# A change to a kernel

A Trainium2 kernel in raw Bass. Each change is traced through the code before it is run; then its result is given, and at the end why.

## The inputs

From the reference program:

~~~python
D_MODEL = 1024
BATCH = 1
SEQ = 512
DEPTH = 2
N_MIXERS = 2
N_META = 16
EXPAND = 2
E_POOL = EXPAND * D_MODEL
POOL_WINDOWS = (2, 4, 8, 16)
N_POOL_GROUPS = len(POOL_WINDOWS)
POOL_GROUP_DIM = E_POOL // N_POOL_GROUPS
E_HGRN = EXPAND * D_MODEL
HGRN_HEAD_DIM = 128
N_HGRN_HEADS = E_HGRN // HGRN_HEAD_DIM
CHUNK = 64
PAD_FRONT = (-N_META) % CHUNK
N_POOL_LAYERS = (DEPTH + 1) // 2
N_HGRN_LAYERS = DEPTH // 2
EPS = 1e-6
N_Q_HEADS = 8
N_KV_HEADS = 2
HEAD_DIM = 64
ATTN_WIDTH = N_Q_HEADS * HEAD_DIM
KV_WIDTH = N_KV_HEADS * HEAD_DIM
WINDOW = 128
ATTN_BLOCK = 128
GMLP_GROUPS = 4
GMLP_GROUP_DIM = 128
GMLP_WIDTH = GMLP_GROUPS * GMLP_GROUP_DIM
CHUNK_2 = 128
SPLITS = (ATTN_WIDTH, KV_WIDTH, KV_WIDTH, ATTN_WIDTH,
          GMLP_WIDTH, GMLP_WIDTH, GMLP_WIDTH, D_MODEL, D_MODEL)
IN_WIDTH = sum(SPLITS)
ALPHA = (2 * DEPTH) ** 0.25
BETA = (8 * DEPTH) ** -0.25
LN_EPS = 1e-5
_drawn_inputs = setup_inputs
def setup_inputs(seed=0):
    out = dict(first_inputs(seed))
    for name, value in second_inputs(seed + 1).items():
        if name != "x":
            out[name + "_2"] = value
    return out
def setup_inputs(seed=0):
    import zlib
    import numpy as np
    out = dict(_drawn_inputs(seed))
    spreads = {}
    factors = {'b_in_2': 8.0,
     'attn_sinks_2': 200.0,
     'gmlp_ln_g_2': 53.878,
     'gmlp_ln_b_2': 50.789,
     'w_spatial_2': 3.029,
     'b_spatial_2': 53.983,
     'b_out_2': 2.807,
     'w_branch_attn_2': 4.01}
    for name, (base, spread) in spreads.items():
        noise = np.random.default_rng([zlib.crc32(name.encode()), seed]).standard_normal(out[name].shape)
        drawn = base * np.exp(spread * noise) if base else spread * noise
        out[name] = __import__('jax').numpy.asarray(drawn.astype(out[name].dtype))
    for name, factor in factors.items():
        out[name] = (out[name] * factor).astype(out[name].dtype)
    return out
~~~

## The kernel

This version passes the check below. Parts that the changes do not touch are left out, as marked.

~~~python
from contextlib import ExitStack
import concourse.bass as bass
from concourse import mybir
F32 = mybir.dt.float32
F32R = mybir.dt.float32r
I32 = mybir.dt.int32
ALU = mybir.AluOpType
ACT = mybir.ActivationFunctionType
AX_X = mybir.AxisListType.X
P = 128
D = 1024
KT = D // P
META = 16
SEQ = 512
T = META + SEQ
TH = T // 2
NG = 4
GT = 4
E = 2048
NH = E // P
CH = SEQ // P
LEVELS = 7
EPS = 1e-6
LN_EPS = 1e-5
DEPTH = 2
# ... lines 26 to 36 left out
NW0, NW1, FNW, PSC, ONW, LBA, LBB, N_V1 = 0, 8, 16, 24, 40, 56, 72, 88
# ... lines 38 to 56 left out
    for stage, count in (("q", 4), ("k", 1), ("v", 1), ("za", 4), ("u", 4)):
# ... lines 58 to 67 left out
A_PLAN = plan_a()
C_PLAN, C_PIECES, C_UNITS = plan_c()
A_ITERS, A_PIECES, A_UNITS = 2, 28, len(A_PLAN)
PAIR_UNITS = [("f", 0), ("f", 1), ("q", 0), ("q", 1), ("i", 0), ("i", 1), ("g", 0), ("g", 1)]
OUT_UNITS = 8
C_STEPS = C_UNITS + 2
PA, UA = 0, KT
PB, UB = PA + A_ITERS * A_PIECES, UA + A_ITERS * A_UNITS
B_PIECES, B_STEPS = 20, 24
PC, UC = PB + NG * B_PIECES, UB + NG * B_STEPS
def program(nc, a, out):
    with ExitStack() as ctx:
        def sb(name, shape, dt=F32, where=ctx):
            return where.enter_context(nc.sbuf_tensor(name, shape, dt))
        def sem(name):
            return ctx.enter_context(nc.semaphore(name))
        acc = [ctx.enter_context(nc.psum_tensor(f"acc{s}", [P, 2, 512], F32)) for s in range(2)]
        aux = ctx.enter_context(nc.psum_tensor("aux", [P, 2, 512], F32))
        aux2 = ctx.enter_context(nc.psum_tensor("aux2", [P, 2, 512], F32))
        h = sb("h", [P, KT, T])
        xhi = sb("xhi", [P, KT, T], F32R)
        xlo = sb("xlo", [P, KT, T], F32R)
# ... lines 90 to 93 left out
        vec1 = sb("vec1", [P, N_V1])
        vec2 = sb("vec2", [P, N_V2])
        ones_d = sb("ones_d", [P, P])
        sq = [sb(f"sq{s}", [P, T]) for s in range(2)]
        rstd = sb("rstd", [P, T])
        xn = [sb(f"xn{s}", [P, T]) for s in range(2)]
# ... lines 100 to 102 left out
        with ExitStack() as in_a:
            xt = sb("xt", [P, CH, D], where=in_a)
            mt = sb("mt", [META, D], where=in_a)
# ... lines 106 to 108 left out
            vpad = [sb(f"vpad{s}", [P, META + T], where=in_a) for s in range(2)]
# ... lines 110 to 113 left out
            sga = [sb(f"sga{s}", [P, T], where=in_a) for s in range(2)]
            ga = sb("ga", [P, GT, T], where=in_a)
# ... lines 116 to 119 left out
        with ExitStack() as in_b:
# ... lines 121 to 124 left out
            qb = heads("qb", [P, SEQ])
            ib = heads("ib", [P, T])
            gb = heads("gb", [P, SEQ])
            tb = [{m: sb(f"tb{m}_{x}", [P, T // m if m <= META else SEQ // m], where=in_b)
                   for m in (2, 4, 8, 16, 32, 64, 128)} for x in range(2)]
            sgb = [sb(f"sgb{x}", [P, T], where=in_b) for x in range(2)]
            snb = [sb(f"snb{x}", [P, T], where=in_b) for x in range(2)]
# ... lines 132 to 182 left out
        hi_ready, lo_ready, lin_done = sem("hi_ready"), sem("lo_ready"), sem("lin_done")
        acc_done = [sem(f"acc_done{s}") for s in range(2)]
        const_landed, x_landed = sem("const_landed"), sem("x_landed")
        c_landed, mask_landed = sem("c_landed"), sem("mask_landed")
        ones_ready, pads_ready = sem("ones_ready"), sem("pads_ready")
        vec_full, vec_ready = sem("vec_full"), sem("vec_ready")
        lb_step, lb_exp = sem("lb_step"), sem("lb_exp")
        sq_ready, sq_used, ms_ready = sem("sq_ready"), sem("sq_used"), sem("ms_ready")
        rstd_ready, xn_ready = sem("rstd_ready"), sem("xn_ready")
# ... lines 192 to 201 stand in the diff
        kv_full, st_ready = sem("kv_full"), sem("st_ready")
        o_full, o2_ready, on_ready = sem("o_full"), sem("o2_ready"), sem("on_ready")
        ot_turned, hm_ready, hr_ready = sem("ot_turned"), sem("hm_ready"), sem("hr_ready")
        zb_ready, zbhi_ready, zblo_ready = sem("zb_ready"), sem("zbhi_ready"), sem("zblo_ready")
# ... lines 206 to 209 left out
        asc_full, asc_ready, arow = sem("asc_full"), sem("asc_ready"), sem("arow")
        aexp, aprob = sem("aexp"), sem("aprob")
        apt_full, apt_ready, ao_full = sem("apt_full"), sem("apt_ready"), sem("ao_full")
        ya_ready, yahi_ready, yalo_ready = sem("ya_ready"), sem("yahi_ready"), sem("yalo_ready")
        vgb_ready, vgg_ready, vgn, vgr_ready = (sem("vgb_ready"), sem("vgg_ready"), sem("vgn"),
                                                sem("vgr_ready"))
        mix_full, yg_step = sem("mix_full"), sem("yg_step")
# ... lines 217 to 221 left out
        passed = {"sp": sem("passed_sp"), "pool": sem("passed_pool"), "dve": sem("passed_dve")}
# ... lines 223 to 234 left out
        def split_hi(act, kind, m, before, landed, freed):
            act.wait_ge(raw_landed[(m // 2) % RAW], landed)
            if freed is not None:
                act.wait_ge(lin_done, freed)
            act.activation(piece(whi, kind, m), raw_view(kind, m), ACT.Copy).then_inc(hi_ready, 1)
# ... lines 240 to 243 left out
        def landed_ab(before, m):
            return before * 4 + 16 * (m // 4 + 1)
# ... lines 246 to 249 left out
        def unit(pe, slot, kind, m, half, K, rhs, tokens, k_wait=None, mid=None):
# ... lines 251 to 253 left out
            for n, (bank, t0, w) in enumerate(parts):
# ... lines 255 to 261 left out
                if mid is not None and n == 0 and tokens == T:
                    mid()
            mm.then_inc(lin_done, 1)
        def of_x(k, t0, w):
            return xhi[:, k, t0:t0 + w], xlo[:, k, t0:t0 + w]
        def acc_all(slot):
# ... lines 268 to 289 stand in the diff
                                   start=(k == 0), stop=(k == KT - 1))
                mm.then_inc(sq_used, 1)
        def inverse_vector(dve, v, src, dst, eps, tokens):
            dve.tensor_scalar(dst, src, eps, None, ALU.add).then_inc(ms_ready, 1)
# ... lines 294 to 320 stand in the diff
        def h_after_out(step0, unit0):
            return lambda eng, k: eng.wait_ge(acc_done[k % 2], unit0 // 2 + k // 2 + 1)
        def q_after(pair, level, x):
            return pair * 2 * (LEVELS + 1) + 2 * level + x + 1
        def k_after(pair, level, x, blocks=False):
# ... lines 326 to 344 left out
        def b_tensor_step(pe, s, pair, par):
            for x in range(2):
                big, small = aux2[:, x, :], aux[:, x, :]
                if s == 0:
                    pe.wait_ge(on_ready, 1 + 2 * pair)
                    pe.wait_ge(zb_ready, 1 + 2 * pair)
                    for c in range(CH):
                        pe.transpose(big[:, P * c:P * c + P],
                                     ib[par][x][:, META + P * c:META + P * c + P], ident[:, :])
                    pe.transpose(small[0:META, 0:P], ib[par][x][:, 0:META], ident[:, :]).then_inc(vt_full, 1)
                elif s <= LEVELS + 1:
# ... lines 356 to 361 stand in the diff
                        if level > 1:
                            pe.wait_ge(k_step, k_after(pair, level - 1, x))
                        pe.wait_ge(sc_done, 16 * pair + 2 * (level - 1) + x + 1)
                    m = 2 ** (level - 1) if level else None
                    for c in range(CH):
                        keys = kb[par][x][:, META + P * c:META + P * c + P]
                        q = qb[par][x][:, P * c:P * c + P]
                        if level == 0:
                            dst = small[:, P * c:P * c + P]
                        else:
                            q = second_halves(q, m)
                            dst = small[:, 64 * c:64 * c + 64].rearrange("p (b m) -> p b m", m=m)
# ... lines 374 to 405 left out
        def b_vector_step(dve, s, pair, par):
            if 1 <= s <= LEVELS + 1:
                level = s - 1
                for x in range(2):
# ... lines 410 to 427 left out
                    dst = ab[x][:, :, :].rearrange("p c (b two m) -> p c b two m", two=2, m=m)[:, :, :, 1, :]
# ... lines 429 to 431 left out
            elif s == LEVELS + 3:
                for x in range(2):
# ... lines 434 to 436 left out
                    dve.tensor_copy(st[x][:, 0, :], aux[:, x, 0:P]).then_inc(st_ready, 1)
                    for c in range(CH - 1):
                        dve.wait_ge(st_ready, 8 * pair + 4 * x + c + 1)
                        dve.scalar_tensor_tensor(out=st[x][:, c + 1, :], in0=st[x][:, c, :],
                                                 scalar=tb[x][128][:, c:c + 1],
                                                 in1=aux[:, x, P * (c + 1):P * (c + 2)],
                                                 op0=ALU.mult, op1=ALU.add).then_inc(st_ready, 1)
            elif s == LEVELS + 4:
                dve.wait_ge(o2_ready, 2 * pair + 2)
                dve.tensor_scalar(om[:, 8:16], om[:, 0:8], 1.0 / P, EPS, ALU.mult, ALU.add)\
                   .then_inc(hm_ready, 1)
                dve.wait_ge(hm_ready, 2 * pair + 1)
                dve.reciprocal(om[:, 16:24], om[:, 8:16]).then_inc(hm_ready, 1)
# ... lines 450 to 455 stand in the diff
                       .then_inc(zb_ready, 1)
                for x in range(2):
                    dve.wait_ge(zbhi_ready, 2 * pair + x + 1)
                    dve.tensor_tensor(zlob[:, 2 * par + x, :], og[x][:, :], zhib[:, 2 * par + x, :],
                                      ALU.subtract).then_inc(zblo_ready, 1)
        def b_scalar_step(act, s, pair, par):
            if s == 0:
                for x in range(2):
                    act.wait_ge(vt_full, 2 * pair + x + 1)
                    act.activation(vt[x][:, :, :], aux2[:, x, :].rearrange("p (c d) -> p c d", c=CH),
                                   ACT.Copy).then_inc(vt_ready, 1)
                    act.activation(vtm[x][:, :], aux[0:META, x, 0:P], ACT.Copy).then_inc(vt_ready, 1)
# ... lines 468 to 473 left out
            elif s == LEVELS + 4:
# ... lines 475 to 483 left out
                for x in range(2):
                    for c in range(CH):
                        r = CH * x + c
                        done = act.activation(xn[x][:, P * c:P * c + P], aux2[:, x, P * c:P * c + P], ACT.Copy,
                                              scale=om[:, 24 + r:25 + r])
                    done.then_inc(on_ready, 1)
            elif s == LEVELS + 5:
                for x in range(2):
                    act.wait_ge(zb_ready, 1 + 2 * pair + x + 1)
                    act.activation(zhib[:, 2 * par + x, :], og[x][:, :], ACT.Copy).then_inc(zbhi_ready, 1)
        def pair_units(i, part):
            if part == "first":
# ... lines 496 to 501 stand in the diff
        STEP_OF = {}
        FREED = {}
# ... lines 504 to 515 left out
        for stage, index, kind, m, half, u in C_PLAN:
# ... lines 517 to 520 left out
        def c_slots():
            att = pv = 0
            order = []
            for entry in C_PLAN:
                stage, index, kind, m, half, u = entry
                for q in range(4 if kind == "vg" else 1):
                    side = []
# ... lines 528 to 557 left out
        def _(sp):
            def const(dst, src):
                sp.dma_start(dst, src).then_inc(const_landed, 16)
# ... lines 561 to 566 left out
            const(rows2[BIN:BOUT, :], a["b_in_2"].rearrange("l (k p) -> (l k) p", p=P))
            const(rows2[BOUT:LNG, :], a["b_out_2"].rearrange("l (k p) -> (l k) p", p=P))
# ... lines 569 to 577 stand in the diff
                    g = 2 * i + gg
                    srcs = [("k8", w_in_a[:, :, bass.ds(512 * g + 256 * c, 256)]) for c in range(2)]
                    srcs += [("k8", w_in_a[:, :, bass.ds(E + 512 * g + 256 * c, 256)]) for c in range(2)]
                    srcs += [("k4", w_grp[:, bass.ds(GT * g, GT), :])]
                    srcs += [("k4", w_out_a[:, bass.ds(GT * g, GT), 512 * c:512 * c + 512]) for c in range(2)]
# ... lines 583 to 603 left out
            with sp.Fori(0, DEPTH) as i:
                before = PC + C_PIECES * i
                chunks = []
                for stage, index, kind, m, half, u in C_PLAN:
# ... lines 608 to 615 left out
                    elif kind == "k4":
                        src = w_bra if stage == "bra" else w_brg
# ... lines 618 to 630 left out
        def _(pool):
# ... lines 632 to 657 left out
            with pool.Fori(0, DEPTH) as i:
# ... lines 659 to 674 left out
                wait_apart(pool, "pool", (acc_done[0], c_done(i, 4)))
# ... lines 676 to 680 left out
        def _(pe):
# ... lines 682 to 684 left out
            pe.wait_ge(x_landed, 16 * (CH + 1))
            for k in range(KT):
                pe.wait_ge(acc_done[k % 2], k // 2)
                for c in range(CH):
# ... lines 689 to 696 stand in the diff
                    pe.wait_ge(acc_done[u % 2], UA // 2 + (A_UNITS // 2) * i + u // 2)
                    pe.wait_ge(lo_ready, PA + A_PIECES * i + m + 1 + CREDIT)
                    if stage == "grp":
                        rhs = lambda k, t0, w: (uhi[:, k, t0:t0 + w], ulo[:, k, t0:t0 + w])
                        k_wait = (lambda k: pe.wait_ge(ulo_ready, 4 * G + k + 1)) if n == 0 else None
                    elif stage == "out":
                        rhs = lambda k, t0, w: (zhia[:, k, t0:t0 + w], zloa[:, k, t0:t0 + w])
                        k_wait = (lambda k: pe.wait_ge(zalo_ready, 4 * G + k + 1)) if n == 0 else None
# ... lines 705 to 711 stand in the diff
                def side():
                    nonlocal slot
                    if process is not None and 1 <= slot <= STEPS:
# ... lines 715 to 729 stand in the diff
                    pe.wait_ge(acc_done[n % 2], u0h + n // 2)
                    pe.wait_ge(lo_ready, p0 + n // 2 + 1 + CREDIT)
                    unit(pe, n % 2, "k4", n // 2, n % 2, GT, z, SEQ,
                         (lambda k: pe.wait_ge(zblo_ready, 4 * g + k + 1)) if n == 0 else None)
            b_pair(None, "first", None)
# ... lines 735 to 805 left out
            with pe.Fori(0, DEPTH) as i:
                for (stage, index, kind, m, half, u), q, side in C_ORDER:
# ... lines 808 to 810 left out
                    if stage == "vg":
# ... lines 812 to 814 left out
                        for c in range(CH):
                            for kk in range(2):
                                k, t0 = 2 * q + kk, META + P * c
# ... lines 818 to 821 left out
                    else:
# ... lines 823 to 832 left out
                        else:
                            rhs = of_x
                            if u == 0:
                                k_wait = lambda k: pe.wait_ge(xlo_ready, 16 + 8 * i + k + 1)
                        unit(pe, u % 2, kind, m, half, GT if kind == "k4" else KT, rhs, SEQ, k_wait)
                        if stage == "wo" and index:
                            mean_part(i, index - 1)
                    for what, n in side:
                        side_tensor(i, what, n)
                mean_part(i, KT - 1)
                for k in range(KT):
# ... lines 844 to 850 stand in the diff
                    mm = pe.transpose(acc[c % 2][:, k // 4, P * (k % 4):P * (k % 4) + P],
                                      h[:, k, META + P * c:META + P * c + P], ident[:, :])
                mm.then_inc(ot_full, 1)
        @block.scalar
# ... lines 855 to 870 stand in the diff
                freed = [max(n + 1 for n, e in enumerate(A_PLAN) if e[4] == f) for f in range(A_PIECES)]
                at = freed[m - PIECES] if m >= PIECES else m - PIECES + 1
                split_hi(act, kinds[m], m, None, 4 * PA + 4 * A_PIECES * i + 16 * (m // 4 + 1),
                         UA + A_UNITS * i + at)
            def u_hi(G, n):
                act.wait_ge(win_step, 1 + 24 * G + 6 * n + 6)
                act.activation(uhi[:, n, :], pu[n % 2][:, :], ACT.Copy).then_inc(uhi_ready, 1)
            with act.Fori(0, A_ITERS) as i:
                for u, (gg, stage, n, kind, m, half) in enumerate(A_PLAN):
# ... lines 880 to 894 stand in the diff
                    if stage == "v" and n or stage == "gate" and n == 0:
                        u_hi(G, (n - 1) % 4)
# ... lines 897 to 908 stand in the diff
                    if process is not None and 1 <= slot <= STEPS:
                        b_scalar_step(act, slot - 1, *process)
# ... lines 911 to 929 stand in the diff
            def b_out_splits(u0, p0, ahead):
                for n in range(1, OUT_UNITS, 2):
                    m = n // 2 + AHEAD
                    if m < 4 or ahead:
                        act.wait_ge(lin_done, u0 + n + 1)
# ... lines 935 to 937 left out
            with act.Fori(0, NG - 1) as i:
                b_pair(i, "odd", (2 * i, 0), "k8")
                b_pair(i, "even", (2 * i + 1, 1), "k4")
                b_out_splits(UB + 24 + B_STEPS * i, PB + 24 + B_PIECES * i, True)
            b_pair(NG - 1, "odd", (2 * (NG - 1), 0), "k4")
# ... lines 943 to 950 stand in the diff
                split_hi(act, C_KIND[m], m, None, landed, freed)
            def att_scalar(i, s):
# ... lines 953 to 962 left out
            def att_scalar_turned(i, s):
                if 1 <= s <= len(ATT):
                    b = ATT[s - 1][1]
                    act.wait_ge(apt_full, 16 * i + s)
                    z, first = (s - 1) % 2, (0 if b else 1)
# ... lines 968 to 974 left out
            with act.Fori(0, DEPTH) as i:
# ... lines 976 to 979 left out
                for (stage, index, kind, m, half, u), q, side in C_ORDER:
# ... lines 981 to 1022 left out
                    for what, s in side:
                        if what == "att":
                            att_scalar_turned(i, s)
                        elif what == "vtc":
                            act.wait_ge(vtc_full, i + 1)
                            act.activation(vtc[:, :, :], aux2[:, 0, :].rearrange("p (c d) -> p c d", c=CH),
                                           ACT.Copy).then_inc(vtc_ready, 1)
                        elif what == "mix":
                            act.wait_ge(yg_step, 1 + 12 * i + 3 * s + 3)
                            act.activation(ygh[:, s, :], xn[s % 2][:, 0:SEQ], ACT.Copy).then_inc(yghi_ready, 1)
# ... lines 1033 to 1035 left out
                    if stage == "brg":
                        act.wait_ge(m_ready, 8 * i + index + 1)
                        act.activation(mhi[:, index, :], gac[:, n, :], ACT.Copy).then_inc(mhi_ready, 1)
                for k in range(KT):
                    act.wait_ge(xc_ready, 8 * i + k + 1)
                    if k >= 2:
                        act.wait_ge(sq_used, 24 + 8 * i + k - 1)
                    act.activation(sq[k % 2][:, 0:SEQ], h[:, k, META:T], ACT.Square).then_inc(sq_ready, 1)
# ... lines 1044 to 1050 stand in the diff
                if c >= 2:
                    act.wait_ge(out_sent[c % 2], 16 * (c // 2))
                act.activation(outt[:, c % 2, 0:512], acc[c % 2][:, 0, :], ACT.Copy).then_inc(ot_ready, 1)
# ... lines 1054 to 1060 stand in the diff
            dve.tensor_copy(vec1[:, :], aux2[:, 0, 0:N_V1]).then_inc(vec_ready, 1)
            dve.wait_ge(vec_full, 2)
            dve.tensor_copy(vec2[:, :], aux2[:, 1, 0:N_V2]).then_inc(vec_ready, 1)
            dve.wait_ge(vec_ready, 2)
            for l in range(DEPTH):
                dve.tensor_scalar(qbias[:, 4 * l:4 * l + 4], vec2[:, NIN2 * l:NIN2 * l + 4], ATT_SCALE, None,
                                  ALU.mult).then_inc(vec_ready, 1)
# ... lines 1068 to 1070 left out
            dve.tensor_tensor(lbt[:, 1, :], l0, lbt[:, 0, :], ALU.subtract).then_inc(lb_step, 1)
            dve.tensor_tensor(lbt[:, 2, :], l1, lbt[:, 0, :], ALU.subtract).then_inc(lb_step, 1)
# ... lines 1073 to 1077 left out
            dve.tensor_tensor(lbt[:, 0, :], lbt[:, 3, :], lbt[:, 6, :], ALU.mult).then_inc(lb_step, 1)
            dve.tensor_tensor(lbt[:, 1, :], lbt[:, 4, :], lbt[:, 6, :], ALU.mult).then_inc(lb_step, 1)
            dve.wait_ge(lb_step, 7)
            dve.tensor_tensor(lbt[:, 2, :], lbt[:, 0, :], lbt[:, 1, :], ALU.add).then_inc(lb_step, 1)
            dve.wait_ge(lb_step, 8)
# ... lines 1083 to 1103 stand in the diff
                            return buf[:, META - by:META - by + T]
                        if n:
                            dve.wait_ge(win_step, 1 + w0)
                        dve.tensor_tensor(shifted(spad[0], 0), shifted(v, 1), shifted(v, 0), ALU.add)\
                           .then_inc(win_step, 1)
                        for j, by in enumerate((2, 4, 8)):
                            dve.wait_ge(win_step, 1 + w0 + j + 1)
                            src, dst = spad[j % 2], spad[1 - j % 2]
                            dve.scalar_tensor_tensor(out=shifted(dst, 0), in0=shifted(src, by), scalar=coef(j),
                                                     in1=shifted(src, 0), op0=ALU.mult, op1=ALU.add)\
                               .then_inc(win_step, 1)
                        dve.wait_ge(win_step, 1 + w0 + 4)
                        dve.tensor_tensor(spad[1][:, META:2 * META], spad[1][:, META:2 * META],
                                          pool_c[:, bass.ds(G, 1), 4:20].rearrange("p g c -> p (g c)"),
                                          ALU.mult).then_inc(win_step, 1)
                        dve.wait_ge(win_step, 1 + w0 + 5)
                        if n >= 2:
                            dve.wait_ge(ulo_ready, 4 * G + n - 1)
                        dve.scalar_tensor_tensor(out=pu[slot][:, :], in0=shifted(spad[1], 0), scalar=coef(3),
# ... lines 1123 to 1133 stand in the diff
                                                 scalar=vec1[:, bass.ds(PSC + GT * G + n, 1)],
                                                 in1=halves(ga[:, n, :]), op0=ALU.mult, op1=ALU.mult)\
                           .then_inc(acc_done[slot], 1)
                    else:
                        dve.wait_ge(lin_done, UA + A_UNITS * i + u + 1)
                        dve.tensor_tensor(halves(h[:, n, :]), acc_all(slot), halves(h[:, n, :]), ALU.add)\
                           .then_inc(acc_done[slot], 1)
                    if kind == "k8" or half == 1:
                        split_lo(dve, A_KINDS[m + AHEAD], m + AHEAD, PA + A_PIECES * i)
                    if stage == "v" and n or stage == "gate" and n == 0:
                        u_lo(G, (n - 1) % 4)
                    if stage == "grp":
# ... lines 1146 to 1152 stand in the diff
                slot = 0
                def side():
                    nonlocal slot
# ... lines 1156 to 1187 stand in the diff
                    dve.tensor_tensor(h[:, n, META:T], acc[n % 2][:, 0, :], h[:, n, META:T], ALU.add)\
                       .then_inc(acc_done[n % 2], 1)
                    m = n // 2 + AHEAD
                    if n % 2 and (m < 4 or ahead):
                        split_lo_at(p0, m, "k4" if m < 4 else "k8")
# ... lines 1193 to 1195 left out
            with dve.Fori(0, NG - 1) as i:
                b_pair(i, "odd", (2 * i, 0), "k8")
                b_pair(i, "even", (2 * i + 1, 1), "k4")
                b_out(UB + 24 + B_STEPS * i, PB + 24 + B_PIECES * i, True)
            b_pair(NG - 1, "odd", (2 * (NG - 1), 0), "k4")
# ... lines 1201 to 1207 stand in the diff
                    p, b = ATT[s]
                    lo, z = (0 if b else P), s % 2
                    dve.wait_ge(asc_full, base + s + 1)
                    for x in range(2):
                        dve.scalar_tensor_tensor(out=sc[z][:, x, lo:], in0=nd[:, lo:], scalar=SLOPES[2 * p + x],
                                                 in1=aux[:, 0, 2 * P * x + lo:2 * P * (x + 1)],
                                                 op0=ALU.mult, op1=ALU.add).then_inc(asc_ready, 1)
                    dve.wait_ge(asc_ready, 1 + 2 * (base + s) + 2)
# ... lines 1216 to 1220 left out
                    dve.tensor_scalar(sm[z][:, 2, :], sm[z][:, 1, :], -1.0, None, ALU.mult).then_inc(arow, 1)
                    dve.tensor_tensor(sm[z][:, 3, :], sink, sm[z][:, 1, :], ALU.subtract).then_inc(arow, 1)
# ... lines 1223 to 1243 left out
            def mix_vector(i, g):
                y, w0 = xn[g % 2][:, 0:SEQ], 12 * i + 3 * g
# ... lines 1246 to 1255 left out
            def vg_norm(i):
                w0 = 22 * i
# ... lines 1258 to 1389 left out
~~~

## The check

Each version is built for the chip and then run in the instruction-level simulator with its race detector on. The run must end, and the outputs must be finite and agree with the reference within bounds. A version can fail by a data race, a semaphore race, a deadlock, NaN or inf, wrong values, a read of memory that it has not written, or a refusal by the build. The simulator fills memory that was never written with NaN and refuses most reads of bytes that still belong to an earlier tile.

## Change 1, to the kernel above

~~~diff
--- before.py
+++ after.py
@@ -192,10 +192,11 @@
         xhi_ready, xlo_ready = sem("xhi_ready"), sem("xlo_ready")
         win_step = sem("win_step")
         uhi_ready, ulo_ready = sem("uhi_ready"), sem("ulo_ready")
-        siga_ready = sem("siga_ready")
+        siga_ready, ga_ready = sem("siga_ready"), sem("ga_ready")
         zahi_ready, zalo_ready = sem("zahi_ready"), sem("zalo_ready")
         a_zero = sem("a_zero")
         sgb_ready, f_ready, k_ready = sem("sgb_ready"), sem("f_ready"), sem("k_ready")
+        snb_ready, qg_ready = sem("snb_ready"), sem("qg_ready")
         vt_full, vt_ready = sem("vt_full"), sem("vt_ready")
         sc_full, sc_done, q_step, k_step = sem("sc_full"), sem("sc_done"), sem("q_step"), sem("k_step")
         kt_full, kt_ready = sem("kt_full"), sem("kt_ready")
@@ -268,22 +269,34 @@
             return acc[slot][:, :, 0:TH]
         def halves(ap):
             return ap.rearrange("p (b t) -> p b t", b=2)
-        def norm_scalar(act, v, tokens, h_ready, final=False):
-            t0 = T - tokens
+        def norm_scalar(act, v, tokens, h_ready):
             for k in range(KT):
                 h_ready(act, k)
-                if k >= 2:
-                    act.wait_ge(sq_used, 8 * v + k - 1)
-                act.activation(sq[k % 2][:, 0:tokens], h[:, k, t0:T], ACT.Square).then_inc(sq_ready, 1)
+                square(act, v, k, T - tokens)
+            root(act, v, tokens)
+            for k in range(KT):
+                act.wait_ge(xn_ready, k + 1)
+                act.activation(xhi[:, k, T - tokens:T], h[:, k, T - tokens:T], ACT.Copy).then_inc(xhi_ready, 1)
+        def weighted_hi(act, v, k, wcol):
+            act.activation(xhi[:, k, :], h[:, k, :], ACT.Copy, scale=vec1[:, wcol + k:wcol + k + 1])\
+               .then_inc(xhi_ready, 1)
+        def weighted_lo(dve, v, k, wcol):
+            dve.wait_ge(xhi_ready, 8 * v + k + 1)
+            dve.scalar_tensor_tensor(out=xlo[:, k, :], in0=h[:, k, :], scalar=vec1[:, wcol + k:wcol + k + 1],
+                                     in1=xhi[:, k, :], op0=ALU.mult, op1=ALU.subtract).then_inc(xlo_ready, 1)
+        def square(act, v, k, t0):
+            if k >= 2:
+                act.wait_ge(sq_used, 8 * v + k - 1)
+            act.activation(sq[k % 2][:, 0:T - t0], h[:, k, t0:T], ACT.Square).then_inc(sq_ready, 1)
+        def root(act, v, tokens):
             act.wait_ge(ms_ready, 2 * v + 2)
             act.activation(rstd[:, 0:tokens], rstd[:, 0:tokens], ACT.Sqrt).then_inc(rstd_ready, 1)
-            for k in range(KT):
-                src = h[:, k, t0:T] if final else xn[k % 2][:, 0:tokens]
-                act.wait_ge(xn_ready, 8 * v + k + 1)
-                act.activation(xhi[:, k, t0:T], src, ACT.Copy).then_inc(xhi_ready, 1)
-        def norm_tensor(pe, v, tokens):
+        def weighted_inverse(dve, v):
+            dve.wait_ge(sq_used, 8 * v + 8)
+            inverse_vector(dve, v, aux[:, :, 0:TH], halves(rstd[:, :]), EPS, T)
+        def norm_tensor(pe, v, tokens, tiles=range(KT)):
             parts = [(1, 0, SEQ)] if tokens == SEQ else [(0, 0, TH), (1, TH, TH)]
-            for k in range(KT):
+            for k in tiles:
                 pe.wait_ge(sq_ready, 8 * v + k + 1)
                 for bank, t0, w in parts:
                     mm = pe.matmul(aux[:, bank, 0:w], ones_d[:, :], sq[k % 2][:, t0:t0 + w],
@@ -294,27 +307,20 @@
             dve.wait_ge(ms_ready, 2 * v + 1)
             dve.reciprocal(rstd[:, 0:tokens], rstd[:, 0:tokens]).then_inc(ms_ready, 1)
             dve.wait_ge(rstd_ready, v + 1)
-        def norm_vector(dve, v, tokens, wcol, final=False):
+        def norm_vector(dve, v, tokens, wcol):
             t0 = T - tokens
             dve.wait_ge(sq_used, 8 * v + 8)
-            if tokens == SEQ:
-                inverse_vector(dve, v, aux[:, 1, :], rstd[:, 0:SEQ], EPS, tokens)
-            else:
-                inverse_vector(dve, v, aux[:, :, 0:TH], halves(rstd[:, :]), EPS, tokens)
+            inverse_vector(dve, v, aux[:, 1, :], rstd[:, 0:SEQ], EPS, tokens)
             def scale(k):
-                if k >= 2 and not final:
-                    dve.wait_ge(xlo_ready, 8 * v + k - 1)
-                dst = h[:, k, t0:T] if final else xn[k % 2][:, 0:tokens]
-                dve.scalar_tensor_tensor(out=dst, in0=h[:, k, t0:T], scalar=vec1[:, wcol + k:wcol + k + 1],
+                dve.scalar_tensor_tensor(out=h[:, k, t0:T], in0=h[:, k, t0:T], scalar=vec1[:, wcol + k:wcol + k + 1],
                                          in1=rstd[:, 0:tokens], op0=ALU.mult, op1=ALU.mult)\
                    .then_inc(xn_ready, 1)
             scale(0)
             for k in range(KT):
                 if k + 1 < KT:
                     scale(k + 1)
-                src = h[:, k, t0:T] if final else xn[k % 2][:, 0:tokens]
                 dve.wait_ge(xhi_ready, 8 * v + k + 1)
-                dve.tensor_tensor(xlo[:, k, t0:T], src, xhi[:, k, t0:T], ALU.subtract)\
+                dve.tensor_tensor(xlo[:, k, t0:T], h[:, k, t0:T], xhi[:, k, t0:T], ALU.subtract)\
                    .then_inc(xlo_ready, 1)
         def x_wait(pe, v):
             return lambda k: pe.wait_ge(xlo_ready, 8 * v + k + 1)
@@ -356,6 +362,7 @@
                     level = s - 1
                     if level == 0:
                         pe.wait_ge(k_ready, 1 + 2 * pair + x + 1)
+                        pe.wait_ge(qg_ready, 2 + 4 * pair + x + 1)
                         pe.wait_ge(vt_ready, 4 * pair + 2 * x + 2)
                     else:
                         pe.wait_ge(q_step, q_after(pair, level - 1, x))
@@ -450,6 +457,7 @@
             elif s == LEVELS + 5:
                 for x in range(2):
                     dve.wait_ge(ot_turned, 2 * pair + x + 1)
+                    dve.wait_ge(qg_ready, 2 + 4 * pair + 2 + x + 1)
                     dve.scalar_tensor_tensor(out=og[x][:, :], in0=aux[:, x, :],
                                              scalar=vec1[:, bass.ds(ONW + 2 * pair + x, 1)],
                                              in1=gb[par][x][:, :], op0=ALU.mult, op1=ALU.mult)\
@@ -496,6 +504,10 @@
                 return 0, UB, PB
             k = 0 if part == "odd" else 1
             return 2 * i + 1 + k, UB + 8 + 8 * k + B_STEPS * i, PB + 8 + 8 * k + B_PIECES * i
+        def pair_half(part, i):
+            if part == "first":
+                return UB // 2
+            return UB // 2 + (4 if part == "odd" else 8) + (B_STEPS // 2) * i
         def c_base(i):
             return UC + C_STEPS * i
         ATT = [(p, b) for p in range(4) for b in range(CH)]
@@ -569,9 +581,6 @@
             const(rows2[LNG:LNB, :], a["ln_g_2"].rearrange("l (k p) -> (l k) p", p=P))
             const(rows2[LNB:N_V2, :], a["ln_b_2"].rearrange("l (k p) -> (l k) p", p=P))
             const(pool_c[:, :, :], a["c_pool"])
-            for c in range(CH):
-                sp.dma_start(xt[:, c, :], a["x"][0][P * c:P * c + P, :]).then_inc(x_landed, 16)
-            sp.dma_start(mt[:, :], a["meta_tokens"]).then_inc(x_landed, 16)
             with sp.Fori(0, A_ITERS) as i:
                 n = 0
                 for gg in range(2):
@@ -689,8 +698,11 @@
                     pe.transpose(acc[k % 2][:, 0, P * c:P * c + P], xt[:, c, P * k:P * k + P], ident[:, :])
                 pe.transpose(acc[k % 2][:, 1, 0:META], mt[:, P * k:P * k + P], ident[0:META, 0:META])\
                   .then_inc(lin_done, 1)
-            pe.wait_ge(ones_ready, 1)
-            norm_tensor(pe, 0, T)
+                if k == 1:
+                    pe.wait_ge(ones_ready, 1)
+                if k >= 2:
+                    norm_tensor(pe, 0, T, [k - 2])
+            norm_tensor(pe, 0, T, [KT - 2, KT - 1])
             with pe.Fori(0, A_ITERS) as i:
                 for u, (gg, stage, n, kind, m, half) in enumerate(A_PLAN):
                     G = 2 * i + gg
@@ -705,7 +717,6 @@
                     else:
                         rhs, k_wait = of_x, (x_wait(pe, 0) if u == 0 else None)
                     unit(pe, u % 2, kind, m, half, KT if kind == "k8" else GT, rhs, T, k_wait)
-            norm_tensor(pe, 1, T)
             def b_pair(i, part, process):
                 pair, u0, p0 = pair_units(i, part)
                 slot = 0
@@ -715,15 +726,13 @@
                         b_tensor_step(pe, slot - 1, *process)
                     slot += 1
                 for j, (what, x) in enumerate(PAIR_UNITS):
-                    pe.wait_ge(acc_done[x], u0_half(part, i) + j // 2)
+                    pe.wait_ge(acc_done[x], pair_half(part, i) + j // 2)
                     pe.wait_ge(lo_ready, p0 + j + 1 + CREDIT)
                     unit(pe, x, "k8", j, 0, KT, of_x, T if what in "fi" else SEQ,
                          x_wait(pe, 1) if part == "first" and j == 0 else None, side)
                     side()
-            def u0_half(part, i):
-                if part == "first":
-                    return UB // 2
-                return UB // 2 + (4 if part == "odd" else 8) + (B_STEPS // 2) * i
+                    if part == "first" and j == 0:
+                        norm_tensor(pe, 1, T)
             def b_out(g, u0h, p0):
                 z = lambda k, t0, w: (zhib[:, k, :], zlob[:, k, :])
                 for n in range(OUT_UNITS):
@@ -844,7 +853,7 @@
                     pe.wait_ge(sq_ready, 24 + 8 * i + k + 1)
                     pe.matmul(aux[:, 0, :], ones_d[:, :], sq[k % 2][:, 0:SEQ], start=(k == 0),
                               stop=(k == KT - 1)).then_inc(sq_used, 1)
-            pe.wait_ge(xn_ready, 24 + 8 * DEPTH)
+            pe.wait_ge(xn_ready, 8 + 8 * DEPTH)
             for c in range(CH):
                 pe.wait_ge(ot_ready, max(0, 2 * (c - 1)))
                 for k in range(KT):
@@ -855,16 +864,18 @@
         def _(act):
             act.sem_inc(apt_ready, 1)
             act.sem_inc(on_ready, 1)
+            for c in range(CH):
+                act.dma_start(xt[:, c, :], a["x"][0][P * c:P * c + P, :]).then_inc(x_landed, 16)
+            act.dma_start(mt[:, :], a["meta_tokens"]).then_inc(x_landed, 16)
             act.wait_ge(lb_step, 3)
             act.activation(lbt[:, 3:5, :], lbt[:, 1:3, :], ACT.Exp).then_inc(lb_exp, 1)
             for k in range(KT):
-                act.wait_ge(lin_done, k + 1)
-                act.activation(h[:, k, META:T], acc[k % 2][:, 0, :], ACT.Copy)
-                act.activation(h[:, k, 0:META], acc[k % 2][:, 1, 0:META], ACT.Copy)\
-                   .then_inc(acc_done[k % 2], 1)
-            norm_scalar(act, 0, T, lambda e, k: e.wait_ge(acc_done[k % 2], k // 2 + 1))
+                act.wait_ge(acc_done[k % 2], k // 2 + 1)
+                weighted_hi(act, 0, k, NW0)
+                square(act, 0, k, 0)
+            root(act, 0, T)
             for m in range(AHEAD):
-                split_hi(act, "k8", m, PA, landed_ab(PA, m), None)
+                split_hi(act, "k8", m, PA, 16 * (m // 4 + 1), None)
             def a_split(i, m):
                 m += AHEAD
                 kinds = (["k8"] * 8 + ["k4"] * 6) * 2 + ["k8"] * AHEAD
@@ -880,15 +891,11 @@
                     G, slot = 2 * i + gg, u % 2
                     if stage != "out":
                         act.wait_ge(lin_done, UA + A_UNITS * i + u + 1)
-                    if stage == "v":
-                        act.wait_ge(win_step, 1 + 24 * G + 6 * max(n - 1, 0))
-                        if n == 0:
-                            act.wait_ge(pads_ready, 4)
-                        act.activation(halves(vpad[slot][:, META:META + T]), acc_all(slot), ACT.Copy)\
-                           .then_inc(acc_done[slot], 1)
-                    elif stage == "gate":
-                        act.activation(halves(sga[slot][:, :]), acc_all(slot), ACT.Sigmoid)\
-                           .then_inc(siga_ready, 1)
+                    if stage == "gate":
+                        act.wait_ge(acc_done[slot], UA // 2 + (A_UNITS // 2) * i + u // 2 + 1)
+                        if n >= 2:
+                            act.wait_ge(ga_ready, 4 * G + n - 1)
+                        act.activation(sga[slot][:, :], ga[:, n, :], ACT.Sigmoid).then_inc(siga_ready, 1)
                     last_of_piece = kind == "k8" or half == 1
                     if last_of_piece:
                         a_split(i, m)
@@ -897,12 +904,18 @@
                     if stage == "grp":
                         act.wait_ge(acc_done[slot], UA // 2 + (A_UNITS // 2) * i + u // 2 + 1)
                         act.activation(zhia[:, n, :], pz[slot][:, :], ACT.Copy).then_inc(zahi_ready, 1)
-            norm_scalar(act, 1, T, lambda e, k: e.wait_ge(acc_done[k % 2], UB // 2 - 4 + k // 2 + 1))
+            for k in range(KT):
+                act.wait_ge(acc_done[k % 2], UB // 2 - 4 + k // 2 + 1)
+                weighted_hi(act, 1, k, NW1)
+            for k in range(KT):
+                square(act, 1, k, 0)
+            root(act, 1, T)
             B_KINDS = ["k8"] * 16 + ["k4"] * 4
             def b_split(p0, m, kind, freed):
                 split_hi(act, kind, m % 4, None, 4 * p0 + 16 * (m // 4 + 1), freed)
             def b_pair(i, part, process, after):
                 pair, u0, p0 = pair_units(i, part)
+                par = int(part == "odd")
                 slot = 0
                 def side():
                     nonlocal slot
@@ -911,19 +924,20 @@
                     slot += 1
                 for j, (what, x) in enumerate(PAIR_UNITS):
                     side()
-                    act.wait_ge(lin_done, u0 + j + 1)
+                    if what != "i":
+                        act.wait_ge(acc_done[x], pair_half(part, i) + j // 2 + 1)
                     if what == "f":
+                        act.wait_ge(qg_ready, 4 * pair + x + 1)
                         act.wait_ge(k_ready, 1 + 2 * pair)
-                        act.activation(halves(sgb[x][:, :]), acc_all(x), ACT.Sigmoid).then_inc(sgb_ready, 1)
-                        act.activation(halves(snb[x][:, :]), acc_all(x), ACT.Sigmoid, scale=-1.0)\
-                           .then_inc(acc_done[x], 1)
-                    elif what == "i":
-                        act.activation(halves(ib[part == "odd"][x][:, :]), acc_all(x), ACT.Copy)\
-                           .then_inc(acc_done[x], 1)
-                    else:
-                        if what == "q":
-                            act.wait_ge(f_ready, 2 * pair + x + 1)
-                        act.activation(sgb[x][:, 0:SEQ], acc[x][:, 0, :], ACT.Sigmoid).then_inc(sgb_ready, 1)
+                        act.activation(sgb[x][:, :], snb[x][:, :], ACT.Sigmoid).then_inc(sgb_ready, 1)
+                        act.activation(snb[x][:, :], snb[x][:, :], ACT.Sigmoid, scale=-1.0)\
+                           .then_inc(snb_ready, 1)
+                    elif what == "q":
+                        act.wait_ge(f_ready, 2 * pair + x + 1)
+                        act.activation(sgb[x][:, 0:SEQ], qb[par][x][:, :], ACT.Sigmoid).then_inc(sgb_ready, 1)
+                    elif what == "g":
+                        act.wait_ge(qg_ready, 2 + 4 * pair + x + 1)
+                        act.activation(sgb[x][:, 0:SEQ], gb[par][x][:, :], ACT.Sigmoid).then_inc(sgb_ready, 1)
                     m = j + AHEAD
                     b_split(p0, m, "k8" if m < 8 else after, u0 + m - 3)
                     side()
@@ -943,8 +957,7 @@
             for s in range(STEPS):
                 b_scalar_step(act, s, 2 * NG - 1, 1)
             b_out_splits(UB + 16 + B_STEPS * (NG - 1), PB + 16 + B_PIECES * (NG - 1), False)
-            norm_scalar(act, 2, SEQ, lambda e, k: e.wait_ge(acc_done[k % 2], UC // 2 - 4 + k // 2 + 1),
-                        final=True)
+            norm_scalar(act, 2, SEQ, lambda e, k: e.wait_ge(acc_done[k % 2], UC // 2 - 4 + k // 2 + 1))
             def c_split(i, m):
                 landed = 4 * PC + 16 * (m // 4 + 1) + (16 * 14 if (m // 2) % 2 == 0 else 16 * 13) * i
                 freed = c_base(i) + (FREED[m - PIECES] if m >= PIECES else 0)
@@ -1044,7 +1057,7 @@
                 act.wait_ge(ms_ready, 6 + 2 * i + 2)
                 act.activation(rstd[:, 0:SEQ], rstd[:, 0:SEQ], ACT.Sqrt).then_inc(rstd_ready, 1)
                 for k in range(KT):
-                    act.wait_ge(xn_ready, 24 + 8 * i + k + 1)
+                    act.wait_ge(xn_ready, 8 + 8 * i + k + 1)
                     act.activation(xhi[:, k, META:T], h[:, k, META:T], ACT.Copy).then_inc(xhi_ready, 1)
             for c in range(CH):
                 act.wait_ge(ot_full, c + 1)
@@ -1054,7 +1067,8 @@
                 act.activation(outt[:, c % 2, 512:1024], acc[c % 2][:, 1, :], ACT.Copy).then_inc(ot_ready, 1)
         @block.vector
         def _(dve):
-            for counted in (zb_ready, asc_ready, ya_ready, yg_step, k_ready, win_step):
+            for counted in (zb_ready, asc_ready, ya_ready, yg_step, k_ready, win_step,
+                            qg_ready, qg_ready):
                 dve.sem_inc(counted, 1)
             dve.memset(lbt[:, 7, :], 0.0).then_inc(lo_ready, CREDIT)
             dve.wait_ge(vec_full, 1)
@@ -1083,21 +1097,38 @@
             dve.tensor_tensor(lb[:, :], lbt[:, 2, :], lbt[:, 0, :], ALU.subtract).then_inc(lb_step, 1)
             dve.wait_ge(lb_step, 9)
             dve.tensor_scalar(oml[:, :], lb[:, :], -1.0, 1.0, ALU.mult, ALU.add).then_inc(lb_step, 1)
-            norm_vector(dve, 0, T, NW0)
+            for k in range(KT):
+                dve.wait_ge(lin_done, k + 1)
+                dve.tensor_copy(h[:, k, META:T], acc[k % 2][:, 0, :])
+                dve.tensor_copy(h[:, k, 0:META], acc[k % 2][:, 1, 0:META]).then_inc(acc_done[k % 2], 1)
+                if k:
+                    weighted_lo(dve, 0, k - 1, NW0)
+            weighted_lo(dve, 0, KT - 1, NW0)
+            weighted_inverse(dve, 0)
             for m in range(AHEAD):
                 split_lo(dve, "k8", m, PA)
             def u_lo(G, n):
                 dve.wait_ge(uhi_ready, 4 * G + n + 1)
                 dve.tensor_tensor(ulo[:, n, :], pu[n % 2][:, :], uhi[:, n, :], ALU.subtract)\
                    .then_inc(ulo_ready, 1)
+            def silu_a(G, n):
+                dve.wait_ge(siga_ready, 4 * G + n + 1)
+                dve.tensor_tensor(ga[:, n, :], ga[:, n, :], sga[n % 2][:, :], ALU.mult).then_inc(ga_ready, 1)
             A_KINDS = (["k8"] * 8 + ["k4"] * 6) * 2 + ["k8"] * AHEAD
             with dve.Fori(0, A_ITERS) as i:
                 for u, (gg, stage, n, kind, m, half) in enumerate(A_PLAN):
                     G, slot = 2 * i + gg, u % 2
                     done = UA // 2 + (A_UNITS // 2) * i + u // 2 + 1
+                    if stage != "out":
+                        dve.wait_ge(lin_done, UA + A_UNITS * i + u + 1)
                     if stage == "v":
+                        v, w0 = vpad[slot], 24 * G + 6 * n
+                        if n == 0:
+                            dve.wait_ge(pads_ready, 4)
+                        dve.wait_ge(win_step, 1 + w0 - 6 * min(n, 1))
+                        dve.tensor_tensor(halves(v[:, META:META + T]), acc_all(slot), halves(rstd[:, :]),
+                                          ALU.mult).then_inc(acc_done[slot], 1)
                         dve.wait_ge(acc_done[slot], done)
-                        v, w0 = vpad[slot], 24 * G + 6 * n
                         def coef(j):
                             return pool_c[:, bass.ds(G, 1), j:j + 1].rearrange("p g c -> p (g c)")
                         def shifted(buf, by):
@@ -1123,11 +1154,14 @@
                                                  in1=shifted(v, 0), op0=ALU.mult, op1=ALU.subtract)\
                            .then_inc(win_step, 1)
                     elif stage == "gate":
-                        dve.wait_ge(siga_ready, 4 * G + n + 1)
-                        dve.tensor_tensor(halves(ga[:, n, :]), acc_all(slot), halves(sga[slot][:, :]),
+                        dve.tensor_tensor(halves(ga[:, n, :]), acc_all(slot), halves(rstd[:, :]),
                                           ALU.mult).then_inc(acc_done[slot], 1)
+                        if n:
+                            silu_a(G, n - 1)
                     elif stage == "grp":
-                        dve.wait_ge(lin_done, UA + A_UNITS * i + u + 1)
+                        if n == 0:
+                            silu_a(G, GT - 1)
+                        dve.wait_ge(ga_ready, 4 * G + n + 1)
                         if n >= 2:
                             dve.wait_ge(zalo_ready, 4 * G + n - 1)
                         dve.scalar_tensor_tensor(out=halves(pz[slot][:, :]), in0=acc_all(slot),
@@ -1146,7 +1180,9 @@
                         dve.wait_ge(zahi_ready, 4 * G + n + 1)
                         dve.tensor_tensor(zloa[:, n, :], pz[slot][:, :], zhia[:, n, :], ALU.subtract)\
                            .then_inc(zalo_ready, 1)
-            norm_vector(dve, 1, T, NW1)
+            for k in range(KT):
+                weighted_lo(dve, 1, k, NW1)
+            weighted_inverse(dve, 1)
             def b_pair(i, part, process, after):
                 pair, u0, p0 = pair_units(i, part)
                 par = int(part == "odd")
@@ -1156,32 +1192,44 @@
                     if process is not None and 1 <= slot <= STEPS:
                         b_vector_step(dve, slot - 1, *process)
                     slot += 1
-                for j, (what, x) in enumerate(PAIR_UNITS):
-                    side()
+                def finish(j):
+                    what, x = PAIR_UNITS[j]
                     col = bass.ds(2 * pair + x, 1)
                     if what == "f":
                         dve.wait_ge(sgb_ready, 6 * pair + x + 1)
                         dve.tensor_scalar(fb[par][x][:, :], sgb[x][:, :], oml[:, col], lb[:, col],
                                           ALU.mult, ALU.add).then_inc(f_ready, 1)
-                        dve.wait_ge(acc_done[x], pair_half(part, i) + j // 2 + 1)
+                        dve.wait_ge(snb_ready, 2 * pair + x + 1)
                         dve.tensor_scalar(kb[par][x][:, :], snb[x][:, :], oml[:, col], None, ALU.mult)\
                            .then_inc(k_ready, 1)
                     elif what in "qg":
                         dve.wait_ge(sgb_ready, 6 * pair + (3 if what == "q" else 5) + x)
                         dst = (qb if what == "q" else gb)[par][x]
-                        dve.tensor_tensor(dst[:, :], acc[x][:, 0, :], sgb[x][:, 0:SEQ], ALU.mult)\
+                        dve.tensor_tensor(dst[:, :], dst[:, :], sgb[x][:, 0:SEQ], ALU.mult)\
+                           .then_inc(qg_ready, 1)
+                for j, (what, x) in enumerate(PAIR_UNITS):
+                    side()
+                    dve.wait_ge(lin_done, u0 + j + 1)
+                    if what in "fi":
+                        dst = (snb if what == "f" else ib[par])[x]
+                        if what == "f":
+                            dve.wait_ge(k_ready, 1 + 2 * pair)
+                        dve.tensor_tensor(halves(dst[:, :]), acc_all(x), halves(rstd[:, :]), ALU.mult)\
                            .then_inc(acc_done[x], 1)
+                    else:
+                        dst = (qb if what == "q" else gb)[par][x]
+                        dve.tensor_tensor(dst[:, :], acc[x][:, 0, :], rstd[:, META:T], ALU.mult)\
+                           .then_inc(acc_done[x], 1)
+                    if j:
+                        finish(j - 1)
                     m = j + AHEAD
                     split_lo_at(p0, m, "k8" if m < 8 else after)
                     side()
+                finish(7)
             def split_lo_at(p0, m, kind):
                 dve.wait_ge(hi_ready, p0 + m + 1)
                 dve.tensor_tensor(piece(wlo, kind, m), raw_view(kind, m), piece(whi, kind, m),
                                   ALU.subtract).then_inc(lo_ready, 1)
-            def pair_half(part, i):
-                if part == "first":
-                    return UB // 2
-                return UB // 2 + (4 if part == "odd" else 8) + (B_STEPS // 2) * i
             def b_out(u0, p0, ahead):
                 for n in range(OUT_UNITS):
                     dve.wait_ge(lin_done, u0 + n + 1)
@@ -1201,7 +1249,7 @@
             for s in range(STEPS):
                 b_vector_step(dve, s, 2 * NG - 1, 1)
             b_out(UB + 16 + B_STEPS * (NG - 1), PB + 16 + B_PIECES * (NG - 1), False)
-            norm_vector(dve, 2, SEQ, FNW, final=True)
+            norm_vector(dve, 2, SEQ, FNW)
             def att_vector(i, s):
                 base = 16 * i
                 if s < len(ATT):
~~~

### Trace

**Step 1. Hunks in order.**
- Semaphores `ga_ready`, `snb_ready` and `qg_ready` are added.
- Norm helpers: `weighted_hi/lo` fold only the weight into `xhi/xlo`, and `rstd` is applied after the matmul. `xn_ready` is now counted only from norm 2.
- PE level 0 waits `qg_ready`, and so does the `og` product. `pair_half` moves.
- The `x`/`meta` loads move from sp to act.
- PE interleaves norm 0 with the transposes and puts norm 1 after B unit 0.
- The last `xn_ready` waits become `8 + ...`.
- act: the `h` copies and accumulator reads leave; sigmoids read `ga`, `snb`, `qb`, `gb`.
- dve: in the prologue, A and B it evacuates every `acc`, with late products `silu_a` and `finish`. `qg_ready` is credited twice.

**Step 2. Loads.** Five DMAs on act each add 16 to `x_landed`, and PE waits `16 * (CH + 1)` = 80, the full total. `xt` and `mt` have no earlier user. The DMA page allows DMAs issued from ACT. Closed.

**Step 3. Norm 0, trips k=0, 2, 7.** dve waits `lin_done` k+1, copies `acc[k % 2]` to `h`, then increments `acc_done[k % 2]`. act waits `k // 2 + 1`, writes `xhi`, then squares. Does act see `vec1`? It passed `lb_step` 3, which dve increments only after `vec_ready` 2. Does dve read its own `h` safely? `weighted_lo` waits `xhi_ready` k+1, which follows `acc_done`.
Can it lock? act at k=2 waits `sq_used` 1. PE supplies that after transposing k=2, which needs only `acc_done[0]` ≥ 1. dve at k=3 needs `xhi_ready` 3, given before square 2. PE's closing call takes tiles 6 and 7, so `sq_used` reaches 8. Norm sums go to `aux` and transposes to `acc`, so no `start` clears another group's bank. The cycle is absent.

**Step 4. `rstd`.** dve waits `ms_ready` 1, takes the reciprocal, and act takes the root at `ms_ready` 2. dve waits `rstd_ready` 1. All later readers in A are on dve, and the next write is dve's own after them. Is the result right? `ones_d` gives every partition the same token factor, so (h·w)·W times `rstd` equals the normalised product. Values agree apart from rounding.

**Step 5. A, stage v.** `acc_done` starts A at 4, which is UA//2. At n=0 dve waits `pads_ready` 4 and `win_step` 1+24G. At n=2 it waits 1+24G+6, so window 0, the last user of `vpad[0]`, is complete. It then waits `acc_done[slot]` ≥ `done` before the window reads `vpad`. The wait removed from act now stands on dve.

**Step 6. A, gate.** dve writes `ga[:, n, :]` and increments; act waits that count and writes `sga[n % 2]`. At n=2 act waits `ga_ready` 4G+1, so silu 0 has read `sga[0]`. n=3 needs 4G+2. Does the next G overwrite `sga[0]` too soon? In grp n=3 dve waited `ga_ready` 4G+4, long before the next gate's `acc_done`. silu 3 runs at grp 0 after `siga_ready` 4G+4, and act supplies that at gate 3, needing silu 1 from dve's gate 2. grp reads `ga` after `ga_ready` 4G+n+1. No cycle.

**Step 7. Norm 1.** act waits each last-out evacuation of `h[:, k]` before overwriting `xhi`. PE has finished the v and gate reads by then. All eight `weighted_hi` precede the squares, so `xlo` completes without PE's norm. PE runs unit 0 and then the norm; act's square 2 waits `sq_used` 9, which PE gives after unit 0. dve evacuates unit 0 only after the inverse. Unit 1 uses the other accumulator. The first process step touches `aux` only in the next pair, whose opening `acc_done` wait follows dve's read of `aux`. Putting the squares inside the `weighted_hi` loop would have been the danger; they are not there.

**Step 8. `qg_ready`.** The credit is 2, plus 4 per pair. act f,x waits 4·pair+x+1. For pair 0 that is 1 and 2, the credits. For pair 1 it is 5 and 6, exactly g0 and g1 of pair 0, the last readers of `sgb[x]`. g,x waits 2+4·pair+x+1, its own q,x. PE level 0 waits the same for q. `og` waits 2+4·pair+2+x+1, meaning g,x. For pair 7 the last value is 34 against a total of 2+32=34. Both credits and all increments are dve's, in order.

**Step 9. B buffers.** dve writes `snb[x]` after `k_ready` 1+2·pair, so the previous pair's k products have read it. act turns it into `sgb` and then overwrites `snb` in place, followed by `snb_ready`; `finish` waits 2·pair+x+1. q waits `f_ready` before reusing `sgb`. `ib` is now written by dve. For pairs 0 to 6 PE's step 0 reads it after the next pair's opening waits on `acc_done[0]` and its own j=7 wait on `acc_done[1]`, which covers units 1, 3 and 5. q and g use `rstd[:, META:T]`, matching SEQ-wide units in bank 0. Each product has one PSUM input.

**Step 10. Ordering inside a pair.** dve j=1 evacuates f1 before `finish(0)`; act's f0 needs only evacuation 0. act q0 needs `f_ready` from `finish(0)`. dve j=3 then runs `finish(2)`. act g0 needs `finish(2)`. `finish(7)` runs after the sides, and no act side in that pair needs it. act's i units lost their `lin_done` wait, but they also lost their accumulator read; `b_split` keeps its own `freed`. No loop of waits is found in the printed lines.

**Step 11. Later counts.** `xn_ready` gets 8 from norm 2 and 8 per final layer, so PE's 8+16=24 is right. act's 8+8i+k+1 fits. `xhi_ready`, `xlo_ready`, `ms_ready` and `sq_used` keep eight (or two) per norm, so the 16 and 24 bases hold.

**Step 12. Hidden places.** Pool's code for B is left out. An in-place change of q after level 0 has to follow PE's level-0 read, now behind `qg_ready`. The overlay of A memory by B tensors: dve's first `snb` write follows all A out units and `zahi_ready`, so printed A readers are done.

**Step 13. Weighing.** No printed line leads to a race, deadlock or wrong value. The riskiest new access is PE's read of `qb`, finished later than `acc_done`; `pe.wait_ge(qg_ready, 2 + 4 * pair + x + 1)` closes it. The version is expected to pass, with residual doubt in the unseen pool waits.

Verdict before the run: it passes the check (chance of passing: 82 in 100).

### Result

The version passed the check.

## Why change 1 passed

A near version deadlocked:

~~~text
DeadlockException: Deadlock detected!
simulate(): machine quiescent with 41 timeline(s) still parked — deadlock:
  core 0 I-611: parked on SemWait { wait: SyncWait { sync_type: semaphore, id: 123, ant_name: Some("xlo_ready"), wait_mode: sem_ge_imm, wait_value: Some(16), wait_reg: None }, receive_overhead_ns: 35 }
  core 0 I-7292: parked on SemWait { wait: SyncWait { sync_type: semaphore, id: 118, ant_name: Some("sq_used"), wait_mode: sem_ge_imm, wait_value: Some(1), wait_reg: None }, receive_overhead_ns: 8 }
[cut]
~~~

From that version to this one:

~~~diff
--- before.py
+++ after.py
@@ -295,7 +295,7 @@
             dve.wait_ge(sq_used, 8 * v + 8)
             inverse_vector(dve, v, aux[:, :, 0:TH], halves(rstd[:, :]), EPS, T)
-        def norm_tensor(pe, v, tokens):
+        def norm_tensor(pe, v, tokens, tiles=range(KT)):
             parts = [(1, 0, SEQ)] if tokens == SEQ else [(0, 0, TH), (1, TH, TH)]
-            for k in range(KT):
+            for k in tiles:
                 pe.wait_ge(sq_ready, 8 * v + k + 1)
                 for bank, t0, w in parts:
@@ -699,6 +699,9 @@
                 pe.transpose(acc[k % 2][:, 1, 0:META], mt[:, P * k:P * k + P], ident[0:META, 0:META])\
                   .then_inc(lin_done, 1)
-            pe.wait_ge(ones_ready, 1)
-            norm_tensor(pe, 0, T)
+                if k == 1:
+                    pe.wait_ge(ones_ready, 1)
+                if k >= 2:
+                    norm_tensor(pe, 0, T, [k - 2])
+            norm_tensor(pe, 0, T, [KT - 2, KT - 1])
             with pe.Fori(0, A_ITERS) as i:
                 for u, (gg, stage, n, kind, m, half) in enumerate(A_PLAN):
~~~

The place most easily broken is the start-up ring of PE, ScalarE and VectorE. ScalarE's `square` at k=2 waits `sq_used` 1, which comes only from PE's norm matmuls. VectorE's evacuation loop runs `weighted_lo(dve, 0, k - 1, NW0)`, so at k=4, after evacuating tile 4, it waits `xhi_ready` 4. ScalarE cannot give that while it is parked in square 2.

In the near version `norm_tensor(pe, 0, T)` stood after all eight transposes. PE could reach k=7, where `pe.wait_ge(acc_done[k % 2], k // 2)` asks `acc_done[1]` ≥ 3. That needs tile 5 evacuated, and VectorE was stopped after tile 4. The ring closed, which matches the message's `sq_used` wait for 1. The parked `xlo_ready` wait for 16 is not PE's norm 1 `x_wait`, although that asks for the same count at k=7: PE takes its instructions in order and is still at the transpose of tile 7. No printed line shows which engine holds that wait. It cannot be met while norm 0 is stuck, so it is downstream of the ring.

Here `norm_tensor(pe, 0, T, [k - 2])` follows each transpose from k=2. Square 0 is already available and `sq_used` 1 arrives before PE asks for the later evacuations. The rule comes from the code's waits: a producer must not stand behind a wait that its own output has to release. The pass does not settle behaviour on a chip (not run).

The trace in hindsight. Step 3 decided it. It asked whether the prologue can lock, found that square 2 needs `sq_used` 1, and placed the supply after transpose 2. It did not list that the matmul also waits `sq_ready` 1 and `ones_ready` 1, nor did it work out the ring that late norm matmuls would form at k=7.

Step 10's "act's f0 needs only evacuation 0" is false as a full list: f0 also waits `qg_ready` 4·pair+1 and `k_ready` 1+2·pair. Both are met by the previous pair or the credits, so the conclusion stands.

Step 13 ranked the `qb` read as riskiest, while the near run points to the prologue. Step 12 rested on left-out Pool and overlay lines; the simulator pass settles those doubts for the simulator alone.

To carry over. When a norm's squares are interleaved with the evacuation of transposes through two-deep buffers, run the first trips on all three engines and check that the matmul freeing the square buffer is issued before PE's wait on an evacuation which depends on it.
